# A change to a kernel

A Trainium2 kernel in raw Bass. Each change is traced through the code before it is run; then its result is given, and at the end why.

## The inputs

From the reference program:

~~~python
D_MODEL = 1024
BATCH = 1
SEQ = 1024
DEPTH = 1
ROPE_THETA = 10000.0
EPS = 1e-6
Q_BLOCK = 128
MLA_HEADS = 4
MLA_Q_RANK = 256
MLA_KV_RANK = 256
MLA_NOPE_DIM = 128
MLA_ROPE_DIM = 64
MLA_V_DIM = 128
DIFF_HEADS = 4
DIFF_QK_DIM = 64
DIFF_V_DIM = 2 * DIFF_QK_DIM
MIX_WIDTH = MLA_HEADS * MLA_V_DIM + DIFF_HEADS * DIFF_V_DIM
IN_SPLITS = (MLA_Q_RANK, MLA_KV_RANK, MLA_ROPE_DIM,
             DIFF_HEADS * 2 * DIFF_QK_DIM, DIFF_HEADS * 2 * DIFF_QK_DIM, DIFF_HEADS * DIFF_V_DIM)
IN_COLS = sum(IN_SPLITS)
N_GROUPS = 4
EXPERTS_PER_GROUP = 8
N_EXPERTS = N_GROUPS * EXPERTS_PER_GROUP
TOP_K = 2
D_EXPERT = 512
MOE_BLOCK = 128
CHUNK = 64
N_MIXERS = 2
CONV_WIDTH = 3
N_HEADS = 16
HEAD_DIM = D_MODEL // N_HEADS
LEFT_CHUNKS = 8
BAND = (LEFT_CHUNKS + 1) * CHUNK
MAX_REL_DIST = 256
N_REL = 2 * MAX_REL_DIST + 1
D_FF = (((8 * D_MODEL + 2) // 3 + 255) // 256) * 256
N_CONV_LAYERS = (DEPTH + N_MIXERS - 1) // N_MIXERS
N_ATTN_LAYERS = DEPTH // N_MIXERS
N_ADA = 6
def setup_inputs(seed=0):
    out = dict(first_inputs(seed))
    for name, value in second_inputs(seed + 1).items():
        if name != "x":
            out[name + "_2"] = value
    return out
def setup_inputs(seed=0):
    import zlib
    import numpy as np
    out = dict(_drawn_inputs(seed))
    spreads = {}
    factors = {'norm1_g': 8.0,
     'q_a_norm_g': 8.0,
     'w_q_up': 2.856,
     'kv_a_norm_g': 8.0,
     'lambda_q1': 8.0,
     'lambda_k1': 2.744,
     'lambda_q2': 200.0,
     'lambda_k2': 2.971,
     'subln_g': 8.0,
     'norm2_g': 4.373,
     'b_router_group': 8.0,
     'b_router_expert': 8.0,
     'norm_gains_2': 3.707}
    for name, (base, spread) in spreads.items():
        noise = np.random.default_rng([zlib.crc32(name.encode()), seed]).standard_normal(out[name].shape)
        drawn = base * np.exp(spread * noise) if base else spread * noise
        out[name] = __import__('jax').numpy.asarray(drawn.astype(out[name].dtype))
    for name, factor in factors.items():
        out[name] = (out[name] * factor).astype(out[name].dtype)
    return out
~~~

## The kernel

This version passes the check below. Parts that the changes do not touch are left out, as marked.

~~~python
from contextlib import ExitStack
import numpy as np
import concourse.bass as bass
from concourse import mybir
ALU = mybir.AluOpType
ACT = mybir.ActivationFunctionType
F32 = mybir.dt.float32
F32R = mybir.dt.float32r
U32 = mybir.dt.uint32
AX_X = mybir.AxisListType.X
ds = bass.ds
P = 128
T = 1024
D = 1024
NT = T // P
KD = D // P
HALF = 512
EPS = 1e-6
QR, KVR, NOPE, ROPE, VD = 256, 256, 128, 64, 128
# ... lines 20 to 42 left out
def sems(nc, g, names):
    made = [nc.alloc_semaphore(n) for n in names.split()]
    g.sems += made
    return made
def sum_columns(pe, out, acc, ones):
# ... lines 48 to 50 left out
def sum_rows(pe, out, acc, ones):
# ... lines 52 to 55 left out
def load_piece(eng, job, k, row, done):
    w, b, cond, section, at = job
# ... lines 58 to 62 left out
def add_piece(dve, job, k, row, acc, step):
    cond = job[2]
    if k == 0:
        o = dve.tensor_scalar(acc, row, cond[:, 0:1], None, ALU.mult)
    elif k < KD:
        o = dve.scalar_tensor_tensor(out=acc, in0=row, scalar=cond[:, k:k + 1], in1=acc, op0=ALU.mult, op1=ALU.add)
    else:
        o = dve.tensor_tensor(acc[0:1, :], acc[0:1, :], row[0:1, :], ALU.add)
    o.then_inc(step, 1)
PIECE = KD + 1
# ... lines 73 to 75 left out
def three_passes(pe, out, stat, mov, start, stop):
    for n, (i, j) in enumerate(((0, 0), (1, 0), (0, 1))):
        o = pe.matmul(out, stat[i], mov[j], start=start and n == 0, stop=stop and n == 2)
    return o
# ... lines 80 to 87 left out
def diff_attention(nc, g, a, h_t, h_at):
# ... lines 89 to 94 left out
    with ExitStack() as ctx:
# ... lines 96 to 110 left out
        x_in = (x_in0, x_in1, x_in2, x_in3, x_in4, x_in5, x_in6, x_in7)
        sec_in = (sec_in0, sec_in1, sec_in2, sec_in3, sec_in4, sec_in5, sec_in6, sec_in7)
        def sb(name, shape, dt=F32):
            return ctx.enter_context(nc.sbuf_tensor("ad_" + name, shape, dt))
# ... lines 115 to 118 left out
        raw, rot = [spare[:, j, :] for j in range(3)], spare[:, 3, :]
# ... lines 120 to 123 left out
        qt = [[x[:, j, :] for j in range(2)] for x in (even, odd)]
        kt = [[x[:, 2 + j, :] for j in range(2)] for x in (even, odd)]
# ... lines 126 to 138 left out
        ps = ctx.enter_context(nc.psum_tensor("ad_ps", [P, 2, T], F32))
        ptr = ctx.enter_context(nc.psum_tensor("ad_ptr", [P, NT, P], F32))
        po = ctx.enter_context(nc.psum_tensor("ad_po", [P, HALF], F32))
        pj = ctx.enter_context(nc.psum_tensor("ad_pj", [P, HALF], F32))
# ... lines 143 to 151 left out
        acc = nc.alloc_sbuf_tensor_at("m_acc", [P, 2, D], F32, offset=e0_at)
# ... lines 153 to 168 left out
        for j, group in enumerate(col_rows):
            at = 0
            for name, _, n in group:
                g.col[name] = g.vcol[:, j, at:at + n]
                at += n
# ... lines 174 to 176 left out
        halves = (slice(0, HALF), slice(HALF, T))
        def quad(s):
# ... lines 179 to 184 stand in the diff
            else:
                eng.wait_ge(proj, 2 * (c - LAT) + 2)
        with nc.Block(no_gpsimd_drain=True) as block:
# ... lines 188 to 196 left out
            def _(sp):
                def load(c):
                    if c >= 2:
                        sp.wait_ge(w_low, 2 * (c - 2) + 2)
                    c0 = 4 * P if c < LAT else col0[(c - LAT) % 3] + ((c - LAT) // 3) * P
# ... lines 202 to 221 left out
                for j, group in enumerate(col_rows):
                    at = 0
# ... lines 224 to 259 left out
            def _(pe):
# ... lines 261 to 275 left out
                def section(i):
                    pe.wait_ge(part, KD * (i + 1))
                    sum_columns(pe, pcol[:, i * KD:(i + 1) * KD], acc[:, i, :], g.ones).then_inc(pcol_done, 1)
                def latents():
# ... lines 280 to 282 left out
                    for k in range(KD):
                        pe.wait_ge(lw_low, k + 1)
                        pe.wait_ge(h_low, k + 1)
                        for c in range(4):
                            for hf in range(2):
                                to = (ps[:, c, halves[hf]] if c < 2 else pss[:, halves[hf]] if c == 2 else (pj, po)[hf][:])
# ... lines 289 to 292 left out
                def shared_latent():
                    pe.wait_ge(lat_raw, 1)
                    for hf in range(2):
                        for k in range(KD):
                            if hf == 0 and k % 4 == 0:
                                pe.wait_ge(w_low, k // 4 + 1)
                            o = three_passes(pe, ps[0:ROPE, 0, halves[hf]], [v[:, k, 0:ROPE] for v in w], [v[:, k, halves[hf]] for v in h_t],
# ... lines 300 to 303 left out
                            pe.wait_ge(lat_raw, 3)
                            sum_squares(0)
# ... lines 306 to 317 stand in the diff
                            between()
                    o.then_inc(proj, 1)
# ... lines 320 to 393 left out
            def _(act):
                def w_leading(c, p):
# ... lines 396 to 404 left out
                    part, m = slice(4 * p, 4 * p + 4), width(c)
                    act.activation(w[0][:, part, 0:m], raw_w[:, c % 2, part, 0:m], ACT.Copy).then_inc(w_high, 1)
# ... lines 407 to 413 left out
                def evict(c, hf):
                    n, j = c // 3, c % 3
                    act.wait_ge(proj, 2 * c + hf + 1)
                    if n and j < 2:
# ... lines 418 to 424 stand in the diff
                        act.wait_ge(lat_out, 32)
                    act.activation((qt, kt)[j][n % 2][0], raw[j], ACT.Copy).then_inc(qk_high, 1)
# ... lines 427 to 552 left out
            def _(dve):
# ... lines 554 to 558 left out
                def w_rest_part(c, p):
                    if c >= CHUNKS:
                        return
                    part, m = slice(4 * p, 4 * p + 4), width(c)
# ... lines 563 to 770 left out
def mla_attention(nc, g, a, finished, jobs):
    scale = float(QH) ** -0.5
    STEPS = HEADS * NT
    FIRST = (("pe", 0), ("pe", 1), ("q", 0), ("q", 1), ("v", 0), ("v", 1), ("k", 0), ("k", 1))
# ... lines 775 to 783 left out
    place = {job: n for n, job in enumerate(order)}
    def lows(n):
        return sum(1 for job in order[:n] if job[0] in "qkt")
    with ExitStack() as ctx:
# ... lines 788 to 792 left out
        def sb(name, shape, dt=F32):
            return ctx.enter_context(nc.sbuf_tensor("am_" + name, shape, dt))
# ... lines 795 to 797 left out
        acc = sb("macc", [P, D])
        pieces = PIECE * len(jobs)
        w = [sb(f"w{j}", [P, 2, QH + KVH], F32R) for j in range(2)]
        qraw = sb("qraw", [ROPE, T])
        rot = sb("rot", [ROPE, T])
        vraw = sb("vraw", [P, T])
        shared = nc.alloc_sbuf_tensor_at("am_qk0", [P, 4, T], F32R, offset=g.dmix_at)
        qt = [[shared[:, j, :] for j in range(2)], [sb(f"qt{j}", [P, T], F32R) for j in range(2)]]
        kt = [[shared[:, 2 + j, :] for j in range(2)], [sb(f"kt{j}", [P, T], F32R) for j in range(2)]]
# ... lines 807 to 815 left out
        ps = ctx.enter_context(nc.psum_tensor("am_ps", [P, 2, T], F32))
        ptr = ctx.enter_context(nc.psum_tensor("am_ptr", [P, NT, P], F32))
        po = ctx.enter_context(nc.psum_tensor("am_po", [P, HALF], F32))
        pj = ctx.enter_context(nc.psum_tensor("am_pj", [P, HALF], F32))
# ... lines 820 to 825 stand in the diff
            @block.gpsimd
            def _(pool):
                nc.clear_and_free_semaphores(finished)
                for t in range(2):
                    load_piece(pool, jobs[0], t, rows[t], part_in[t])
                for t in range(pieces):
                    i, k = t // PIECE, t % PIECE
                    cond, row = jobs[i][2], rows[t % 2]
                    pool.wait_ge(part_in[t % 2], 16 * (t // 2 + 1))
                    if t:
                        pool.wait_ge(step, t)
# ... lines 837 to 855 left out
            def _(sp):
# ... lines 857 to 877 left out
                for h in range(HEADS):
                    sp.dma_start(g.dmix[:, h, :], g.o_dram[h]).then_inc(g.o_in[h], 16)
# ... lines 880 to 895 stand in the diff
                    pj_free(place["t", h, hf])
                    pe.wait_ge(pj_out, place["v", h, 1] + 1)
                    for n in range(4):
                        o = pe.transpose(pj[:, n * P:(n + 1) * P], vraw[:, hf * HALF + n * P:hf * HALF + (n + 1) * P], g.ident[:])
                    o.then_inc(proj, 1)
                def ahead(job, h):
                    if job is None:
                        return
                    kind, hf = job
                    if kind == "t":
# ... lines 906 to 963 left out
            def _(act):
                def w_leading(n):
                    if n == 0:
                        act.wait_ge(g.mla_in, 32)
                    else:
                        act.wait_ge(w_in, 32 * n)
                        act.wait_ge(proj, place["k", n - 1, 1] + 1)
                    act.activation(w[0][:], raw_w[:], ACT.Copy).then_inc(w_high, 1)
                def evict(kind, n, hf):
                    at = place[kind, n, hf]
                    act.wait_ge(proj, at + 1)
# ... lines 975 to 991 stand in the diff
                        return
                    kind, hf = job
                    n = h if kind == "t" else h + 1
                    if n < HEADS:
                        evict(kind, n, hf)
                def pe_leading(n):
                    act.wait_ge(roped, n + 1)
                    act.activation(qpe[n % 2][0:ROPE, :], qraw[:], ACT.Copy).then_inc(pe_high, 1)
# ... lines 1000 to 1044 left out
            def _(dve):
                def w_rest(n):
                    dve.wait_ge(w_high, n + 1)
                    dve.tensor_tensor(w[1][:], raw_w[:], w[0][:].bitcast(F32), ALU.subtract).then_inc(w_low, 1)
                def rest(kind, n, hf):
                    dve.wait_ge(pj_out, place[kind, n, hf] + 1)
                    if kind == "t":
# ... lines 1052 to 1058 stand in the diff
                    kind, hf = job
                    n = h if kind == "t" else h + 1
                    if n < HEADS:
                        rest(kind, n, hf)
                def by_angles(n):
                    dve.wait_ge(swapped, 32 * (n + 1))
                    dve.tensor_tensor(qraw[:], qraw[:], g.cs[0:ROPE, 0, :], ALU.mult).then_inc(cos_done, 1)
                    dve.tensor_tensor(rot[:], rot[:], g.cs[0:ROPE, 1, :], ALU.mult).then_inc(sin_done, 1)
                def rope_sum(n):
                    dve.wait_ge(cos_done, n + 1)
                    dve.wait_ge(sin_done, n + 1)
                    dve.tensor_tensor(qraw[:], qraw[:], rot[:], ALU.add).then_inc(roped, 1)
# ... lines 1071 to 1125 left out
def attention_out(nc, g, a, mix_b, consts, load_router, w_in, b_in, jobs):
    with ExitStack() as ctx:
# ... lines 1128 to 1133 left out
        row_in, x_in, x_out = (row_in0, row_in1, row_in2), (x_in0, x_in1, x_in2), (x_out0, x_out1, x_out2)
        h_out, part_in, raw_in = (h_out0, h_out1), (part_in0, part_in1), (raw_in0, raw_in1)
        def sb(name, shape, dt=F32):
            return ctx.enter_context(nc.sbuf_tensor("po_" + name, shape, dt))
        wr, br = consts[0:2]
        raw, dmix = g.raw, g.dmix
# ... lines 1140 to 1149 left out
        acc = sb("macc", [P, 2, D])
# ... lines 1151 to 1157 left out
        halves = (slice(0, HALF), slice(HALF, D))
        def bank(n):
            return n if n < 4 else n % 2
# ... lines 1161 to 1476 left out
    def sb(name, shape):
        return where.enter_context(nc.sbuf_tensor("r_" + name, shape, F32, side="right"))
# ... lines 1479 to 1491 left out
        step, ex, prefix, done, gated, spread, table, known, listed, owners, owned = sems(nc, g, "r_step r_ex r_prefix r_done r_gated r_spread r_table r_known r_listed "
                                                                                             "r_owners r_owned")
        def sb(name, shape, dt=F32):
            return ctx.enter_context(nc.sbuf_tensor("r_" + name, shape, dt))
# ... lines 1496 to 1668 left out
def experts(nc, g, a, finished, ahead):
    PIECES, RAW, CUT = 12, E_RAW, 6
    with ExitStack() as ctx:
# ... lines 1672 to 1675 left out
        y_out, got, raw_in, idx_ready = (y_out0, y_out1), g.e_got, g.e_raw_in, g.e_idx_ready
        def sb(name, shape, dt=F32):
            return ctx.enter_context(nc.sbuf_tensor("e_" + name, shape, dt))
        raw, idx, xg = g.e_raw, g.e_idx, g.e_xg
# ... lines 1680 to 1682 left out
        at = sb("at", [P, FE])
# ... lines 1684 to 1688 left out
        py = ctx.enter_context(nc.psum_tensor("e_py", [P, D], F32))
# ... lines 1690 to 1692 left out
        y_rows = g.y_dram.rearrange("(n p) d -> n p d", p=P)
# ... lines 1694 to 1701 left out
        with nc.Block(no_gpsimd_drain=True) as block:
# ... lines 1703 to 1802 left out
            def _(dve):
# ... lines 1804 to 1823 left out
                def step(j, b, r):
# ... lines 1825 to 1856 left out
            def _(act):
# ... lines 1858 to 1877 left out
                def step(j, b):
# ... lines 1879 to 1913 left out
                store_y(2 * m, 0)
                store_y(2 * m + 1, 1)
# ... lines 1916 to 1922 stand in the diff
                 "asked raw_in0 raw_in1 raw_in2 high low used c_out u_done t1 t2 t3 freed y_high y_low halo "
                 "part_in0 part_in1 step sec_ps sec_out")
        (sums, col_out, ab, x_out, rows_in0, rows_in1, rows_in2, rows_in3, first, added, x_sq, x_root, x_inv, normed, n_sq,
         n_root, n_inv, unit_done, turned, full_done, h_high, h_low,
         asked, raw_in0, raw_in1, raw_in2, high, low, used, c_out, u_done, t1, t2, t3, freed, y_high, y_low, halo,
         part_in0, part_in1, step, sec_ps, sec_out) = sems(nc, g, " ".join("s_" + s for s in names.split()))
        raw_in, part_in = (raw_in0, raw_in1, raw_in2), (part_in0, part_in1)
# ... lines 1930 to 1936 stand in the diff
        full = nc.alloc_sbuf_tensor_at("s_full", [P, 2, HALF], F32, offset=full_at)
        u = sb("u", [P, T + 2])
        t = nc.alloc_sbuf_tensor_at("s_t", [P, 2, T], F32, offset=g.gate_at)
        ss = sb("ss", [P, 6, NT])
        ps = [ctx.enter_context(nc.psum_tensor(f"s_ps{i}", [P, 1, T], F32)) for i in range(3)]
        pm = ctx.enter_context(nc.psum_tensor("s_pm", [P, D], F32))
        pieces = PIECE * len(jobs)
        to = [(g.gate2[:, 0, :], True), (g.mod2[:, 1, 0:KD], False), (g.mod2[:, 1, KD:], False), (g.gate2[:, 1, :], True)]
# ... lines 1945 to 1947 left out
        halves = (slice(0, HALF), slice(HALF, T))
        def unit(n):
# ... lines 1950 to 1955 left out
        with nc.Block(no_gpsimd_drain=True) as block:
            @block.sync
            def _(sp):
                sp.wait_ge(rows_in[0], 32)
                for j, s in enumerate(order):
                    sp.dma_start(raw[:, j], w_v[:, :, s, 0:P]).then_inc(raw_in[j], 16)
# ... lines 1962 to 1964 left out
                with sp.Fori(1, KD) as f:
                    for j, s in enumerate(order):
# ... lines 1967 to 1972 stand in the diff
                for n in range(NT):
                    if n >= 4:
# ... lines 1975 to 1980 left out
                for t in range(2):
                    load_piece(pool, jobs[0], t, parts[:, t, :], part_in[t])
                for t in range(2, pieces):
                    pool.wait_ge(step, t - 1)
                    load_piece(pool, jobs[t // PIECE], t % PIECE, parts[:, t % 2, :], part_in[t % 2])
            @block.tensor
            def _(pe):
# ... lines 1988 to 2006 left out
                def product(f, j, h):
                    pe.wait_ge(low, 3 * f + j + 4)
                    if j == 0:
                        pe.wait_ge(c_out, f + 1)
                    elif j == 1:
# ... lines 2012 to 2014 left out
                    for k in range(KD):
                        o = three_passes(pe, ps[j][:, 0, halves[h]], [x[:, j, k, :] for x in w], [x[:, k, halves[h]] for x in h_t],
                                         k == 0, k == KD - 1)
                    if h == 1:
                        o.then_inc(used, 1)
                def section(i):
# ... lines 2021 to 2027 stand in the diff
                    sum_columns(pe, ps[2][:, 0, i * KD:(i + 1) * KD], parts[:, i, :], g.ones).then_inc(sums, 1)
# ... lines 2029 to 2031 left out
                pe.wait_ge(low, 6)
# ... lines 2033 to 2043 left out
                for j in range(3):
                    for k in range(4, KD):
# ... lines 2046 to 2056 stand in the diff
                def leading(f, j):
                    act.wait_ge(raw_in[j], 16 * f + 16)
                    act.wait_ge(used, 3 * f + j + 1)
                    act.activation(w[0][:, j], raw[:, j], ACT.Copy).then_inc(high, 1)
# ... lines 2061 to 2096 left out
                def section(i):
                    act.wait_ge(sec_ps, i + 1)
                    act.activation(to[i][0], pm[:, 0:(D if to[i][1] else KD)], ACT.Copy).then_inc(sec_out, 1)
# ... lines 2100 to 2130 left out
                scaled(7)
                for c in range(KD, 2 * KD):
# ... lines 2133 to 2139 stand in the diff
            def _(dve):
                dve.sem_inc(low, 3)
# ... lines 2142 to 2145 left out
                def rest(f, j):
                    dve.wait_ge(high, 3 * f + j + 1)
                    dve.tensor_tensor(w[1][:, j], raw[:, j], w[0][:, j].bitcast(F32), ALU.subtract).then_inc(low, 1)
                def add(n):
                    dve.wait_ge(rows_in[n % 4], 32 * (n // 4 + 1))
                    if n == 0:
                        dve.wait_ge(x_in, 16)
# ... lines 2153 to 2166 left out
                def split(c):
                    half, k = c // KD, c % KD
                    dve.wait_ge(full_done, c + 1)
                    dve.tensor_copy(h_t[0][:, k, halves[half]], full[:, c % 2, :]).then_inc(h_high, 1)
                    dve.wait_ge(h_high, c + 1)
                    dve.tensor_tensor(h_t[1][:, k, halves[half]], full[:, c % 2, :], h_t[0][:, k, halves[half]].bitcast(F32),
                                      ALU.subtract).then_inc(h_low, 1)
                def add_part(t):
                    i, k = t // PIECE, t % PIECE
# ... lines 2176 to 2192 stand in the diff
                    dve.scalar_tensor_tensor(out=t[:, 1, :], in0=u[:, 1:T + 1], scalar=cw[:, ds(KD + f, 1)],
                                             in1=t[:, 0, :], op0=ALU.mult, op1=ALU.add).then_inc(t2, 1)
# ... lines 2195 to 2218 stand in the diff
                dve.tensor_copy(g.b_col[:], g.mod2[:, 0, 0:8]).then_inc(ab, 1)
                add(0)
# ... lines 2221 to 2249 left out
                inverse(7)
                for c in range(KD, 2 * KD):
# ... lines 2252 to 2258 stand in the diff
    N1 = N0 + 7 * NS
    NH = NT // 2
    KH = KD // 2
    with ExitStack() as ctx:
        names = ("raw_in0 raw_in1 raw_in2 raw_in3 gain_in gg o_high o_low xr_in0 xr_in1 xr_in2 xr_in3 xs_out0 xs_out1 xs_out2 xs_out3 "
                 "done squared rooted inv scaled added xsq xroot xinv unit_done turned h_done ab "
                 "w_in0 w_in1 high low used b_high b_low t_made silu p1_out u2_done c11_done x_done u3_done c22_done c12_done c21_done "
                 "s_made s11 s12 acted")
        (raw_in0, raw_in1, raw_in2, raw_in3, gain_in, gg, o_high, o_low, xr_in0, xr_in1, xr_in2, xr_in3, xs_out0, xs_out1, xs_out2, xs_out3,
         done, squared, rooted, inv, scaled, added, xsq, xroot, xinv, unit_done, turned, h_done, ab,
         w_in0, w_in1, high, low, used, b_high, b_low, t_made, silu, p1_out, u2_done, c11_done, x_done, u3_done, c22_done, c12_done, c21_done,
         s_made, s11, s12, acted) = sems(nc, g, " ".join("w_" + s for s in names.split()))
# ... lines 2271 to 2273 left out
        raw_in, xr_in, xs_out = (raw_in0, raw_in1, raw_in2, raw_in3), (xr_in0, xr_in1, xr_in2, xr_in3), (xs_out0, xs_out1, xs_out2, xs_out3)
        w_in, a_out, d_in, a_in = (w_in0, w_in1), (a_out0, a_out1), (d_in0, d_in1), (a_in0, a_in1, a_in2, a_in3)
        def at(name, shape, offset, dt=F32):
            return nc.alloc_sbuf_tensor_at("w_" + name, shape, dt, offset=offset)
        o_at = []
        wo = []
        for j in range(2):
            o_at.append(nc.sbuf_base)
            wo.append(ctx.enter_context(nc.sbuf_tensor(f"w_out{j}", [P, KD, D], F32R)))
        e_at = nc.sbuf_base
        term = ctx.enter_context(nc.sbuf_tensor("w_term", [P, D], F32))
        xr01 = ctx.enter_context(nc.sbuf_tensor("w_xr", [P, 2, D], F32))
        unit = ctx.enter_context(nc.sbuf_tensor("w_unit", [P, D], F32))
        ring = [ctx.enter_context(nc.sbuf_tensor(f"w_ring{j}", [P, 7, KH, P], F32R)) for j in range(2)]
        raw_at = nc.sbuf_base
        raw = ctx.enter_context(nc.sbuf_tensor("w_raw", [P, 2, 2, KD, P], F32))
        o_raw = at("o_raw", [P, 4, D], raw_at)
        ss = ctx.enter_context(nc.sbuf_tensor("w_ss", [P, 12, NT], F32))
        act_rows = at("act", [P, 2, T], g.gate_at)
        xr = [xr01[:, 0, :], xr01[:, 1, :], act_rows[:, 0, :], act_rows[:, 1, :]]
        gr = g.gate2[:, 0, :]
        h = at("h", [P, KD, T], y_at[0])
        of = [at(f"o_full{j}", [P, KD, D], o_at[j]) for j in range(2)]
# ... lines 2297 to 2302 left out
        B11, B21 = pair_of(y_t[1], lo_half), pair_of(y_t[1], hi_half)
# ... lines 2304 to 2312 left out
        a_t = [[y_t[1][:, 4 + c, lo_half] for c in range(4)], [y_t[1][:, 4 + c, hi_half] for c in range(4)]]
# ... lines 2314 to 2317 left out
        rows = at("rows", [P, NT, D], y_at[0])
        ps = ctx.enter_context(nc.psum_tensor("w_ps", [P, 8, HALF], F32))
        w_up = a["ffn_w_gate_up_2"][0].rearrange("(k p) (s n) -> p s k n", p=P, s=2)
        w_down = a["ffn_w_down_2"][0].rearrange("(f p) n -> f p n", p=P)
# ... lines 2322 to 2327 stand in the diff
            return (7 * b + q) % 8
        def slot(n):
            return (n + 6) % 7
        def operand(n):
            if n < N0 or n >= N1:
                m = n if n < N0 else n - N1
                return raw[:, (m // 4) % 2, m % 2, back if m % 4 >= 2 else front, :]
            i, q = (n - N0) // 7, (n - N0) % 7
            return strassen_operand(i % 2, q)
        def strassen_operand(b, q):
            if q in (0, 1, 6):
                return raw[:, b, q // 6, front if q == 0 else back, :]
            return s_tmp[{3: 0, 2: 1, 4: 2, 5: 3}[q]]
        d_banks = ((2, 4), (4, 6), (6, 8), (0, 2))
# ... lines 2342 to 2352 stand in the diff
                    for u in range(2):
                        sp.dma_start(raw[:, b, u], w_up[:, u, :, ds(f * P, P)]).then_inc(w_in[b], 16)
                sp.wait_ge(o_low, KD)
# ... lines 2356 to 2364 left out
                for s in range(2, 4):
                    sp.wait_ge(low, 4 * (s - 1))
# ... lines 2367 to 2439 left out
            def _(pe):
# ... lines 2441 to 2510 left out
                for hh in range(2):
                    for f in range(KF):
# ... lines 2513 to 2515 left out
                        for m in range(NH):
                            if f == 0:
# ... lines 2518 to 2521 left out
                                elif m >= 2:
                                    pe.wait_ge(acted, KF + m - 1)
                            for c in range(2):
                                o = three_passes(pe, ps[:, d_banks[m][0] + c, :], [v[t % 4][:, m * P:(m + 1) * P] for v in a_t],
                                                 [v[t % 2][:, c * HALF:(c + 1) * HALF] for v in d_w], f == 0, f == KF - 1)
                            if f == KF - 1 and m < NH - 1:
                                o.then_inc(down, 1)
                        o.then_inc(d_used, 1)
# ... lines 2530 to 2537 stand in the diff
                        act.wait_ge(gg, 1)
# ... lines 2539 to 2542 left out
                    act.activation(unit[:].rearrange("p (c n) -> p c n", c=2), tile_ps(n), ACT.Square, accum_out=ss[:, 0, n:n + 1]).then_inc(squared, 1)
                    act.wait_ge(squared, n + 1)
                    act.activation(ss[:, 1, n:n + 1], ss[:, 0, n:n + 1], ACT.Sqrt, bias=g.eps[:], scale=1.0 / D).then_inc(rooted, 1)
                def x_square(n):
# ... lines 2547 to 2549 left out
                    to = tile_ps(n) if n else unit[:].rearrange("p (c n) -> p c n", c=2)
                    act.activation(to, xr[n % 4].rearrange("p (c n) -> p c n", c=2), ACT.Square, accum_out=ss[:, 3, n:n + 1]).then_inc(xsq, 1)
# ... lines 2552 to 2590 left out
                def pair(i, b, r):
# ... lines 2592 to 2597 left out
                    for q in range(2, 6):
                        next_leading(i + 1, 1 - b, q)
# ... lines 2600 to 2605 stand in the diff
                act.wait_ge(w_in[1], 32)
                for n in range(4, 7):
# ... lines 2608 to 2729 left out
                    out_square(1, m)
            @block.vector
# ... lines 2732 to 2738 stand in the diff
                    dve.wait_ge(inv, n + 1)
                    dve.scalar_tensor_tensor(out=term[:].rearrange("p (c n) -> p c n", c=2), in0=tile_ps(n), scalar=ss[:, 2, n:n + 1],
                                             in1=gr.rearrange("p (c n) -> p c n", c=2), op0=ALU.mult, op1=ALU.mult).then_inc(scaled, 1)
                    dve.wait_ge(scaled, n + 1)
                    dve.wait_ge(xr_in[n % 4], 16 * (n // 4 + 1))
                    dve.tensor_tensor(xr[n % 4], xr[n % 4], term[:], ALU.add).then_inc(added, 1)
# ... lines 2745 to 2747 left out
                def rest(n, to, src):
                    dve.wait_ge(high, n + 1)
                    dve.tensor_tensor(ring[1][:, to], src, ring[0][:, to].bitcast(F32), ALU.subtract).then_inc(low, 1)
# ... lines 2751 to 2806 left out
                dve.scalar_tensor_tensor(out=g.a_col[:], in0=g.mod2[:, 1, 8:16], scalar=1.0, in1=g.col["g2"], op0=ALU.add, op1=ALU.mult)
                dve.tensor_copy(g.b_col[:], g.mod2[:, 1, 0:8]).then_inc(ab, 1)
# ... lines 2809 to 2815 stand in the diff
                evict(0)
                evict(1)
# ... lines 2818 to 2935 left out
def build(nc, a, out, stop=None):
    g = Program()
    with ExitStack() as ctx:
        g.sems = []
        def sb(name, shape, dt=F32):
            return ctx.enter_context(nc.sbuf_tensor(name, shape, dt))
        g.ident = sb("ident", [P, P])
        g.ones = sb("ones", [P, P])
# ... lines 2944 to 2962 left out
        g.y_dram = nc.dram_tensor("y_rows", [Y_BLOCKS * P, D], F32, kind="Internal").ap()
        def pair(where, name, chunks):
            return [where.enter_context(nc.sbuf_tensor(f"{name}{j}", [P, chunks, T], F32R)) for j in range(2)]
        first_sections = [(a["w_ada"], a["b_ada"], g.cond[:, 0, :], 2 + n, n) for n in range(4)]
        second_sections = [(a["ada_w_2"], a["ada_b_2"], g.cond[:, 1, :], n, 4 + n) for n in range(6)]
        mixed = ExitStack()
        with ExitStack() as early:
            g.cs = early.enter_context(nc.sbuf_tensor("cos_sin", [P, 2, T], F32, side="right"))
            g.lat, g.lat_at = [], []
            for j in range(2):
                g.lat.append(early.enter_context(nc.sbuf_tensor(f"lat{j}", [P, 4, T], F32R, side="right")))
# ... lines 2974 to 2977 left out
            with ExitStack() as hidden:
                h_t, h_at = [], []
                for j in range(2):
                    h_t.append(hidden.enter_context(nc.sbuf_tensor(f"h1_{j}", [P, KD, T], F32R, side="right")))
                    h_at.append(nc.sbuf_top)
                diff_attention(nc, g, a, h_t, h_at)
            g.mix_a = [mixed.enter_context(nc.sbuf_tensor(f"mix_a{j}", [P, HEADS, T], F32R)) for j in range(2)]
            g.raw = mixed.enter_context(nc.sbuf_tensor("raw_rows", [P, 2, D], F32))
            g.dmix_at = nc.sbuf_base
            g.dmix = mixed.enter_context(nc.sbuf_tensor("dmix", [P, HEADS, T], F32))
            g.raw_in = [nc.alloc_semaphore(f"raw_in{k}") for k in range(2)]
            g.o_in = [nc.alloc_semaphore(f"o_in{h}") for h in range(HEADS)]
# ... lines 2990 to 2993 left out
        with ExitStack() as first:
            g.gate = first.enter_context(nc.sbuf_tensor("gate", [P, 2, D], F32, side="right"))
            g.gate_at = nc.sbuf_top
            mix_b = [mixed.enter_context(nc.sbuf_tensor(f"mix_b{j}", [P, HEADS, T], F32R)) for j in range(2)]
# ... lines 2998 to 3005 left out
            g.gate2 = ctx.enter_context(nc.sbuf_tensor("gate2", [P, 2, D], F32))
            held = ExitStack()
            parts = held.enter_context(nc.sbuf_tensor("section_rows", [P, 2, D], F32))
            fg_at = nc.sbuf_base
            acc = held.enter_context(nc.sbuf_tensor("section_sum", [P, D], F32))
            fg = nc.alloc_sbuf_tensor_at("final_gain", [P, D], F32, offset=fg_at)
            expert_in = ExitStack()
            g.e_raw = expert_in.enter_context(nc.sbuf_tensor("e_raw", [P, E_RAW, 2, FE], F32))
            g.e_idx = [expert_in.enter_context(nc.sbuf_tensor(f"e_idx{b}", [P, 1], U32)) for b in range(2)]
            g.e_xg = [expert_in.enter_context(nc.sbuf_tensor(f"e_xg{b}", [P, D], F32)) for b in range(2)]
            g.e_raw_in = [nc.alloc_semaphore(f"e_raw_in{r}") for r in range(E_RAW)]
            g.e_got = [nc.alloc_semaphore(f"e_got{b}") for b in range(2)]
            g.e_idx_ready = nc.alloc_semaphore("e_idx_ready")
# ... lines 3019 to 3024 left out
            x2_in, acc_in = sems(nc, g, "x2_in column_parts_in")
            def ahead(sp):
                sp.dma_start(g.x[:], g.x_dram.rearrange("(n p) d -> p n d", p=P)).then_inc(x2_in, 16)
                for i in range(2):
                    sp.dma_start(parts[:, i, :], g.acc_dram[4 + i]).then_inc(acc_in, 16)
                sp.dma_start(fg[:], a["final_norm_g"].partition_broadcast(P)).then_inc(acc_in, 16)
            with expert_in:
                experts(nc, g, a, finished, ahead)
            h_t, h_at = [], []
            for j in range(2):
                h_at.append(nc.sbuf_base)
                h_t.append(hidden.enter_context(nc.sbuf_tensor(f"h2_{j}", [P, KD, T], F32R)))
            room = nc.alloc_sbuf_tensor_at("h2_room", [P, KD, T], F32, offset=h_at[1])
            with x2:
                x_at = nc.sbuf_top
                y_rows = x2.enter_context(nc.sbuf_tensor("y_pairs", [P, 4, 2, D], F32, side="right"))
# ... lines 3041 to 3049 stand in the diff
    ang = inv.astype(np.float32)[:, None] * np.arange(T, dtype=np.float32)[None, :]
# ... lines 3051 to 3084 left out
~~~

## The check

Each version is built for the chip and then run in the instruction-level simulator with its race detector on. The run must end, and the outputs must be finite and agree with the reference within bounds. A version can fail by a data race, a semaphore race, a deadlock, NaN or inf, wrong values, a read of memory that it has not written, or a refusal by the build. The simulator fills memory that was never written with NaN and refuses most reads of bytes that still belong to an earlier tile. The race detector takes semaphore waits and drains, with what follows from them, as order. Queue order serves between TensorE's matmuls and transposes, except in the row-tile case below; on another engine it does not order a compute instruction's write after an earlier compute instruction's read, whatever the distance. It also counts as data races, when nothing orders them, two engines on one PSUM bank and 32-partition quadrant, reads included; two matmuls from different row tiles of one tiling mode into one bank and quadrant; and two Pool instructions in which different Q7 cores both read or both write the same 16 partitions, the cores being counted from each operand's start partition. A wait on an engine's compute instruction covers its earlier compute instructions. Most reads of SBUF or PSUM bytes last written under another tensor's name are refused, padding included.

## Change 1, to the kernel above

~~~diff
--- before.py
+++ after.py
@@ -179,6 +179,8 @@
             return slice((s % 4) * P, (s % 4 + 1) * P)
         def width(c):
             return ROPE if c == LAT - 1 else P
+        def projected(c, hf):
+            return (po if c < 3 and hf else pj)[:]
         def chunk_done(eng, c):
             if c < LAT:
                 eng.wait_ge(kproj, 1)
@@ -306,12 +308,14 @@
                     o.then_inc(kproj, 1)
                     sum_squares(1)
                 def project(c, hf, between=None):
-                    if 2 * c + hf:
+                    if c >= 3:
                         pe.wait_ge(pj_out, 2 * c + hf)
+                    elif c:
+                        pe.wait_ge(pj_out, 2 * c + hf - 1)
                     for k in range(KD):
                         if hf == 0 and k % 4 == 0:
                             pe.wait_ge(w_low, 2 * (LAT + c) + k // 4 + 1)
-                        o = three_passes(pe, pj[:], [x[:, k, :] for x in w], [x[:, k, halves[hf]] for x in h_t], k == 0, k == KD - 1)
+                        o = three_passes(pe, projected(c, hf), [x[:, k, :] for x in w], [x[:, k, halves[hf]] for x in h_t], k == 0, k == KD - 1)
                         if hf == 1 and k == 3:
                             o.then_inc(w_used, 1)
                         if k == 3 and between is not None:
@@ -418,7 +422,7 @@
                         act.wait_ge(qk_ready, 2 * (n - 1) + j + 1)
                     if n and j == 2:
                         act.wait_ge(vturned, n)
-                    act.activation(raw[j][:, halves[hf]], pj[:], ACT.Copy).then_inc(pj_out, 1)
+                    act.activation(raw[j][:, halves[hf]], projected(c, hf), ACT.Copy).then_inc(pj_out, 1)
                 def qk_leading(n, j):
                     act.wait_ge(roped, 2 * n + j + 1)
                     if n == 1:
@@ -820,6 +824,8 @@
         halves = (slice(0, HALF), slice(HALF, T))
         first_col = {"pe": NOPE, "q": 0, "k": QH, "v": QH + NOPE}
         latent = {"pe": 0, "q": 0, "k": 2, "v": 2}
+        def bank(n):
+            return (po if n < len(FIRST) and n % 2 else pj)[:]
         def quad(s):
             return slice((s % 4) * P, (s % 4 + 1) * P)
         with nc.Block(no_gpsimd_drain=True) as block:
@@ -880,16 +886,17 @@
             @block.tensor
             def _(pe):
                 def pj_free(n):
-                    if n:
-                        pe.wait_ge(pj_out, n)
-                        if lows(n):
-                            pe.wait_ge(pj_low, lows(n))
+                    before = n - 1 if n < len(FIRST) else n
+                    if before > 0:
+                        pe.wait_ge(pj_out, before)
+                        if lows(before):
+                            pe.wait_ge(pj_low, lows(before))
                 def project(kind, n, hf):
                     pj_free(place[kind, n, hf])
                     pe.wait_ge(w_low, n + 1)
                     m, c0 = (ROPE if kind == "pe" else P), first_col[kind]
                     for k in range(2):
-                        o = three_passes(pe, pj[0:m, :], [x[:, k, c0:c0 + m] for x in w],
+                        o = three_passes(pe, bank(place[kind, n, hf])[0:m, :], [x[:, k, c0:c0 + m] for x in w],
                                          [x[:, latent[kind] + k, halves[hf]] for x in g.lat], k == 0, k == 1)
                     o.then_inc(proj, 1)
                 def turn_v(h, hf):
@@ -975,17 +982,17 @@
                     if kind == "pe":
                         if n:
                             act.wait_ge(pe_low, n)
-                        to, src = qraw[:, halves[hf]], pj[0:ROPE, :]
+                        to, src = qraw[:, halves[hf]], bank(at)[0:ROPE, :]
                     elif kind == "v":
                         if n:
                             act.wait_ge(proj, place["t", n - 1, 1] + 1)
-                        to, src = vraw[:, halves[hf]], pj[:]
+                        to, src = vraw[:, halves[hf]], bank(at)
                     elif kind == "t":
                         if n:
                             act.wait_ge(pv_low, 2 * n)
                         to, src = v[0][:, 4 * hf:4 * hf + 4, :].rearrange("p n d -> p (n d)"), pj[:]
                     else:
-                        to, src = (qt if kind == "q" else kt)[n % 2][0][:, halves[hf]], pj[:]
+                        to, src = (qt if kind == "q" else kt)[n % 2][0][:, halves[hf]], bank(at)
                     act.activation(to, src, ACT.Copy).then_inc(pj_out, 1)
                 def ahead(job, h):
                     if job is None:
@@ -1052,7 +1059,7 @@
                         to = [x[:, 4 * hf:4 * hf + 4, :].rearrange("p n d -> p (n d)") for x in v]
                     else:
                         to = [x[:, halves[hf]] for x in (qt if kind == "q" else kt)[n % 2]]
-                    dve.tensor_tensor(to[1], pj[:], to[0].bitcast(F32), ALU.subtract).then_inc(pj_low, 1)
+                    dve.tensor_tensor(to[1], bank(place[kind, n, hf]), to[0].bitcast(F32), ALU.subtract).then_inc(pj_low, 1)
                 def ahead(job, h):
                     if job is None or job[0] not in "qkt":
                         return
@@ -1916,7 +1923,7 @@
                 for b in range(2):
                     act.wait_ge(y_out[b], 16 * m + 32)
                     act.sem_inc(all_done, 1)
-def combine_conv(nc, g, a, x_in, acc_in, parts, acc, fg, h_t, room, y_t, y, jobs):
+def combine_conv(nc, g, a, x_in, acc_in, parts, acc, fg, h_t, room, y_t, y, o_in, jobs):
     with ExitStack() as ctx:
         names = ("sums col_out ab x_out rows_in0 rows_in1 rows_in2 rows_in3 first added x_sq x_root x_inv normed n_sq n_root n_inv "
                  "unit_done turned full_done h_high h_low "
@@ -1930,7 +1937,10 @@
         rows_in = (rows_in0, rows_in1, rows_in2, rows_in3)
         def sb(name, shape, dt=F32):
             return ctx.enter_context(nc.sbuf_tensor("s_" + name, shape, dt))
+        accs = (acc, sb("macc", [P, D]))
+        o_early_at = nc.sbuf_base
         raw = sb("raw", [P, 3, KD, P])
+        o_early = nc.alloc_sbuf_tensor_at("out_w_early", [P, 3, D], F32, offset=o_early_at)
         w = [sb(f"w{j}", [P, 3, KD, P], F32R) for j in range(2)]
         full_at = nc.sbuf_base
         cc = sb("cc", [P, T])
@@ -1967,6 +1977,9 @@
                         sp.wait_ge(low, 3 * f + j + 1)
                         sp.sem_inc(asked, 1)
                         sp.dma_start(raw[:, j], w_v[:, :, s, ds(f * P, P)]).then_inc(raw_in[j], 16)
+                for k in range(3):
+                    sp.wait_ge(low, 3 * KD + k + 1)
+                    sp.dma_start(o_early[:, k, :], a["conv_w_out_2"][0][k * P:(k + 1) * P, :]).then_inc(o_in[k], 16)
                 sp.wait_ge(x_out, 16 * NT)
             @block.gpsimd
             def _(pool):
@@ -2021,7 +2034,7 @@
                     pe.wait_ge(step, PIECE * (i + 1))
                     if i:
                         pe.wait_ge(sec_out, i)
-                    (sum_rows if to[i][1] else sum_columns)(pe, pm, acc, g.ones).then_inc(sec_ps, 1)
+                    (sum_rows if to[i][1] else sum_columns)(pe, pm, accs[i % 2], g.ones).then_inc(sec_ps, 1)
                 pe.sem_inc(used, 3)
                 pe.wait_ge(acc_in, 48)
                 for i in range(2):
@@ -2046,11 +2059,12 @@
                         first_product(1, j, k)
                 for f in range(1, KD):
                     for j in range(3):
-                        if j == 1 and f % 2 == 0:
+                        if (f, j) in ((3, 1), (5, 1), (7, 1)):
                             section(f // 2 - 1)
+                        if (f, j) == (7, 2):
+                            section(3)
                         product(f, j, 0)
                         product(f, j, 1)
-                section(3)
             @block.scalar
             def _(act):
                 act.sem_inc(c_out, 1)
@@ -2133,7 +2147,7 @@
                     affine(c)
                 for f in range(KD):
                     chunk(f, f == KD - 1)
-                    if f and f % 2 == 0:
+                    if f in (3, 5, 7):
                         section(f // 2 - 1)
                 section(3)
             @block.vector
@@ -2176,17 +2190,19 @@
                     dve.wait_ge(part_in[t % 2], 16 * (t // 2 + 1))
                     if t:
                         dve.wait_ge(step, t)
-                    if k == 0 and i:
-                        dve.wait_ge(sec_ps, i)
-                    add_piece(dve, jobs[i], k, parts[:, t % 2, :], acc[:], step)
+                    if k == 0 and i >= 2:
+                        dve.wait_ge(sec_ps, i - 1)
+                    add_piece(dve, jobs[i], k, parts[:, t % 2, :], accs[i % 2][:], step)
                 def chunk(f, last):
-                    part = PIECE * (f // 2) + 4 * (f % 2)
+                    def part(t):
+                        if not last:
+                            add_part(5 * f + t)
                     dve.wait_ge(c_out, f + 2)
                     if not last:
                         rest(f + 1, 0)
                     dve.wait_ge(used, 3 * f + 5)
                     dve.tensor_tensor(u[:, 2:], cc[:], ps[1][:, 0, :], ALU.mult).then_inc(u_done, 1)
-                    add_part(part)
+                    part(0)
                     dve.wait_ge(u_done, f + 2)
                     dve.tensor_scalar(t[:, 0, :], u[:, 0:T], cw[:, ds(f, 1)], None, ALU.mult).then_inc(t1, 1)
                     dve.wait_ge(t1, f + 1)
@@ -2195,24 +2211,25 @@
                     dve.wait_ge(t2, f + 1)
                     dve.scalar_tensor_tensor(out=t[:, 0, :], in0=u[:, 2:T + 2], scalar=cw[:, ds(2 * KD + f, 1)],
                                              in1=t[:, 1, :], op0=ALU.mult, op1=ALU.add).then_inc(t3, 1)
-                    add_part(part + 1)
+                    part(1)
                     dve.wait_ge(t3, f + 1)
                     if not last:
                         rest(f + 1, 1)
                     dve.wait_ge(used, 3 * f + 6)
                     dve.tensor_tensor(t[:, 1, :], t[:, 0, :], ps[2][:, 0, :], ALU.mult).then_inc(freed, 1)
-                    if f % 2:
-                        add_part(part + 2)
+                    part(2)
                     dve.wait_ge(freed, f + 2)
                     if not last:
                         rest(f + 1, 2)
                     if f == 0:
                         dve.wait_ge(x_out, 16 * NT)
                     dve.tensor_copy(y_t[0][:, ds(f, 1), :], t[:, 1:2, :]).then_inc(y_high, 1)
-                    add_part(part + 2 + f % 2)
+                    part(3)
                     dve.wait_ge(y_high, f + 1)
                     dve.tensor_tensor(y_t[1][:, ds(f, 1), :], t[:, 1:2, :], y_t[0][:, ds(f, 1), :].bitcast(F32), ALU.subtract).then_inc(y_low, 1)
-                    add_part(part + 3 + f % 2)
+                    part(4)
+                    if f == KD - 2:
+                        part(5)
                     dve.wait_ge(y_low, f + 1)
                 dve.wait_ge(col_out, 1)
                 dve.scalar_tensor_tensor(out=g.a_col[:], in0=g.mod2[:, 0, 8:16], scalar=1.0, in1=g.col["g0"], op0=ALU.add, op1=ALU.mult)
@@ -2252,7 +2269,8 @@
                     split(c)
                 for f in range(KD):
                     chunk(f, f == KD - 1)
-def conv_out_ffn(nc, g, a, y_t, y_at, out):
+    return o_early
+def conv_out_ffn(nc, g, a, y_t, y_at, o_in, o_early, out):
     NC = 2
     NS = KF - NC
     N0 = 4 * NC
@@ -2322,6 +2340,8 @@
         w_out = a["conv_w_out_2"][0]
         out_rows = out[0].rearrange("(n p) d -> p n d", p=P)
         x_v = g.x_dram.rearrange("(n p) d -> n p d", p=P)
+        def out_raw(k):
+            return o_early[:, k, :] if k < 3 else o_raw[:, (k - 3) % 4, :]
         def tile_ps(n):
             return ps[:, 2 * (n % 3):2 * (n % 3) + 2, :]
         def bank(b, q):
@@ -2342,11 +2362,11 @@
         with nc.Block(no_gpsimd_drain=True) as block:
             @block.sync
             def _(sp):
-                sp.dma_start(unit[:], a["norm_gains_2"][0, 1].partition_broadcast(P)).then_inc(gain_in, 16)
-                for k in range(KD):
-                    if k >= 4:
+                for k in range(3, KD):
+                    if k >= 7:
                         sp.wait_ge(o_low, k - 3)
-                    sp.dma_start(o_raw[:, k % 4, :], w_out[k * P:(k + 1) * P, :]).then_inc(raw_in[k % 4], 16)
+                    sp.dma_start(o_raw[:, (k - 3) % 4, :], w_out[k * P:(k + 1) * P, :]).then_inc(raw_in[(k - 3) % 4], 16)
+                sp.dma_start(term[:], a["norm_gains_2"][0, 1].partition_broadcast(P)).then_inc(gain_in, 16)
                 for n in range(4):
                     sp.dma_start(xr[n], x_v[n]).then_inc(xr_in[n], 16)
                 def load_pair(s, f, b):
@@ -2530,8 +2550,11 @@
             @block.scalar
             def _(act):
                 def out_high(k):
-                    act.wait_ge(raw_in[k % 4], 16 * (k // 4 + 1))
-                    act.activation(wo[0][:, k, :], o_raw[:, k % 4, :], ACT.Copy).then_inc(o_high, 1)
+                    if k < 3:
+                        act.wait_ge(o_in[k], 16)
+                    else:
+                        act.wait_ge(raw_in[(k - 3) % 4], 16 * ((k - 3) // 4 + 1))
+                    act.activation(wo[0][:, k, :], out_raw(k), ACT.Copy).then_inc(o_high, 1)
                 def square(n):
                     act.wait_ge(done, n + 1)
                     if n == 0:
@@ -2600,6 +2623,7 @@
                     silu_second(i)
                 for k in range(KD):
                     out_high(k)
+                act.wait_ge(o_low, 3)
                 act.wait_ge(w_in[0], 32)
                 for n in range(4):
                     leading(n, slot(n), operand(n))
@@ -2732,7 +2756,7 @@
             def _(dve):
                 def out_low(k):
                     dve.wait_ge(o_high, k + 1)
-                    dve.tensor_tensor(wo[1][:, k, :], o_raw[:, k % 4, :], wo[0][:, k, :].bitcast(F32), ALU.subtract).then_inc(o_low, 1)
+                    dve.tensor_tensor(wo[1][:, k, :], out_raw(k), wo[0][:, k, :].bitcast(F32), ALU.subtract).then_inc(o_low, 1)
                 def evict(n):
                     dve.wait_ge(rooted, n + 1)
                     dve.reciprocal(ss[:, 2, n:n + 1], ss[:, 1, n:n + 1]).then_inc(inv, 1)
@@ -2809,7 +2833,7 @@
                 for k in range(KD):
                     out_low(k)
                 dve.wait_ge(gain_in, 16)
-                dve.tensor_tensor(gr, gr, unit[:], ALU.mult).then_inc(gg, 1)
+                dve.tensor_tensor(gr, gr, term[:], ALU.mult).then_inc(gg, 1)
                 dve.wait_ge(gg, 1)
                 for n in range(7):
                     rest(n, slot(n), operand(n))
@@ -3041,9 +3065,10 @@
                 y_at = (x_at, nc.sbuf_top)
                 y_t = [nc.alloc_sbuf_tensor_at(f"y2_{j}", [P, KD, T], F32R, offset=y_at[j]) for j in range(2)]
                 with hidden:
-                    combine_conv(nc, g, a, x2_in, acc_in, parts, acc, fg, h_t, room, y_t, y_rows, second_sections[2:6])
+                    o_in = sems(nc, g, "out_w_in0 out_w_in1 out_w_in2")
+                    o_early = combine_conv(nc, g, a, x2_in, acc_in, parts, acc, fg, h_t, room, y_t, y_rows, o_in, second_sections[2:6])
                 held.close()
-                conv_out_ffn(nc, g, a, y_t, y_at, out)
+                conv_out_ffn(nc, g, a, y_t, y_at, o_in, o_early, out)
 def constants():
     half = ROPE // 2
     inv = np.float32(10000.0) ** (-np.arange(0, ROPE, 2, dtype=np.float32) / np.float32(ROPE))
~~~

### Trace

1. The hunks, in order.
- diff_attention: `projected` sends hf=1 of c<3 to `po`; `project` waits on `pj_out` relaxed; ACT `evict` reads `projected`.
- mla_attention: `bank(n)` sends odd jobs below 8 to `po`; `pj_free` relaxed; PE, ACT and DVE use `bank`.
- combine_conv: second accumulator `s_macc`; `out_w_early` [P,3,D] aliased on `s_raw`; three SP loads on `o_in`; `section` calls moved on PE and ACT; `add_part` rescheduled, `sec_ps` wait relaxed.
- conv_out_ffn: `out_raw(k)`; loads k=3..7 into `o_raw`; gain goes to `term`; new `act.wait_ge(o_low, 3)`.
- build: three semaphores `o_in`, `o_early` passed on.

2. diff `project`. Job n=2c+hf; even jobs below 6 use `pj`, odd ones `po`. Job 2 waits `pj_out`>=1 (job 0 evicted), job 3 waits 2 (job 1 evicted), job 5 waits 4. Job 6 (c=3) waits 6, so job 5's read of `po` precedes it. Job 1 has no `pj_out` wait: is `po` free of `latents()` data? `latents` writes `(pj, po)[hf]` for c=3. `pe.wait_ge(lat_raw, 3)` inside `shared_latent` is the candidate; which evictions raise `lat_raw`, and the first attention write of `po`, are in lines left out. `po` and `pj` are [P,512] fp32, one bank each, so the matmul output is legal and ACT and PE sit on different banks.

3. mla `pj_free`. FIRST is pe0,pe1,q0,q1,v0,v1,k0,k1, taken as jobs 0..7. Job 2 (`pj`): before=1, `pj_out`>=1. Job 4 (`pj`): before=3, `pj_out`>=3, lows(3)=1, the DVE read of q0. Job 5 (`po`): lows(4)=2, q1. Job 7 (`po`): before=6, v1 evicted. Job 8: before=8, `pj_out`>=8, lows(8)=4, both banks drained before any later job. The "t" jobs lie at 8 or beyond, so `bank` in DVE `rest` returns `pj`, matching `turn_v`. ACT and DVE on one bank are kept apart by `dve.wait_ge(pj_out, place+1)`.

4. Part schedule. pieces=9*4=36. Chunks f=0..6 issue parts 5f..5f+4, which is 0..34, and f=6 adds part(5)=35. All 36 come once and in order, so `dve.wait_ge(step, t)` holds its meaning. Sections end at parts 8 (f=1), 17 (f=3, part 2), 26 (f=5, part 1), 35 (f=6).

5. Accumulator reuse. Part 18 (i=2, chunk 3, part(3)) waits `sec_ps`>=1, section 0 having read `accs[0]`. Part 27 (i=3, chunk 5, part(2)) waits `sec_ps`>=2 for `accs[1]`. `s_macc` is first written by part 9's `tensor_scalar` (k==0), before any read. `sum_rows` now receives `accs[i % 2]`, the same kind of tensor as `acc`.

6. Can the moved sections deadlock?
- PE section(0) at (3,1) needs `step`>=9, met in DVE chunk 1. Then `sec_ps`=1 arrives before product(3,1), which DVE chunk 3 waits for (`used`>=14); part 18 passes.
- PE section(1) at (5,1) needs `step`>=18 (chunk 3) and `sec_out`>=1 (ACT after chunk 3). Part 27 follows `used`>=21, later than this section.
- PE section(2) at (7,1), index 7//2-1=2, needs `step`>=27 and `sec_out`>=2 (ACT after chunk 5).
- PE section(3) at (7,2) needs `step`>=36 (end of DVE chunk 6, which needs `used`>=24, product(6,2), and `high` up to 24) and `sec_out`>=3, which ACT gives after `chunk(7, True)`. If ACT's chunk 7 waited for product(7,2) (`used`>=27) this would be a cycle. With last=True no `leading(8, j)` exists, since `raw_in[j]` never reaches 144; of the products of f=7, the `cc` eviction needs product(7,0) only. Its body is left out. On the printed lines no cycle forms.

7. The SP loads into `o_early`. `raw` is 3*8*128*4=12288 bytes a partition; `o_early` is 3*1024*4=12288, slot k over `raw[:, k]`. `low` starts at 3, and `rest(f, j)` raises it to 3f+j+4; `rest(7, k)` gives 25+k. The wait is `3 * KD + k + 1`=25+k. `rest(7, k)` waited `high`>=22+k, so ACT's read of `raw[:, k]` is covered too, and through it the last DMA into that slot. Nothing reads `s_raw` afterwards. This write is ordered.

8. Where `o_early` lies when conv_out_ffn runs. Let B be the left base at `parts`. `parts` 8 KiB and `acc` 4 KiB end at B+12. `expert_in` has closed, so `h2_0`, `h2_1` take B+12..B+76 KiB. `macc` takes B+76..80, so `o_early` is B+80..92. After `hidden` and `held` close, conv_out_ffn starts at B: `wo[0]` B..32, `wo[1]` 32..64, `term` 64..68, `xr01` 68..76, `unit` 76..80, `ring[0]` (7*4*128*4=14336 bytes) 80..94. This takes no left allocation in the omitted lines 3019 to 3024 and none between; `x2` appears to be on the right side. So `o_early` lies inside `ring[0]`, and before `o_raw` at B+108.

9. Who writes B+80..92 first? `leading` writes `ring[0]` on ACT. The new `act.wait_ge(o_low, 3)` precedes it and covers DVE `out_low(0..2)`. ACT's own reads in `out_high(0..2)` are covered as well, since `out_low(2)` waited `o_high`>=3. `rest` writes `ring[1]` at B+94 and beyond, outside `o_early`. The early DMAs into `term` (64..68) and `xr01` (68..76) stay below B+80. If the layout were 4 KiB lower, `unit` would overlap; its first printed write is `square(0)` on ACT, after the same wait. The bytes were last written under `out_w_early` and are read under that name. The DMAs cross the block end, and `act.wait_ge(o_in[k], 16)` closes them; DVE inherits that through `o_high`. Whether `o_in` is cleared between the blocks is not printed.

10. `o_raw` ring. k=3..6 fill slots 0..3 with `raw_in` at 16; k=7 reuses slot 0, ACT waits `raw_in[0]`>=16*(1+1)=32. SP waits `o_low`>=4, which is `out_low(3)`, the reader of slot 0. One DMA is in flight per semaphore. `sp.wait_ge(o_low, KD)` still guards the aliased `raw`.

11. Gain in `term`. DVE waits `gain_in`>=16, reads `term`, then `dve.wait_ge(gg, 1)` orders the later `evict` write of `term` after that read. `unit` is now first written by `square(0)` as an output.

12. Space. `macc` adds 4 KiB in combine_conv. Left use there is about 76+4+12+24+4+4 KiB above B, and the right holds two 32 KiB tensors, with `gate`; B is not printed, so the total cannot be formed. Three more semaphores count against the 256 on the core, of which some are reserved.

13. Weighing. No fault is certain on the printed lines. The open points are job 1's write of `po` in diff_attention, ACT's `chunk(7, True)` against section(3), and the layout in step 8. The riskiest new access is the read of `o_early` inside `ring[0]`'s bytes, closed by `act.wait_ge(o_low, 3)`. The forecast is a pass.

Verdict before the run: it passes the check (chance of passing: 72 in 100).

### Result

The version passed the check. It also gave the right result on a Trainium2 chip.

## Why change 1 passed

A near version read memory that it had not written, or went out of bounds:

~~~text
RuntimeError: Attempt to read data for sbuf tensor w_o_early_11220 (id: 192) accessed memory that's potentially conflicting with
  - s_raw (line 1939, 
~~~

From that version to this one:

~~~diff
--- before.py
+++ after.py
@@ -1941,4 +1941,5 @@
         o_early_at = nc.sbuf_base
         raw = sb("raw", [P, 3, KD, P])
+        o_early = nc.alloc_sbuf_tensor_at("out_w_early", [P, 3, D], F32, offset=o_early_at)
         w = [sb(f"w{j}", [P, 3, KD, P], F32R) for j in range(2)]
         full_at = nc.sbuf_base
@@ -1979,5 +1980,5 @@
                 for k in range(3):
                     sp.wait_ge(low, 3 * KD + k + 1)
-                    sp.dma_start(raw[:, k].rearrange("p k q -> p (k q)"), a["conv_w_out_2"][0][k * P:(k + 1) * P, :]).then_inc(o_in[k], 16)
+                    sp.dma_start(o_early[:, k, :], a["conv_w_out_2"][0][k * P:(k + 1) * P, :]).then_inc(o_in[k], 16)
                 sp.wait_ge(x_out, 16 * NT)
             @block.gpsimd
@@ -2269,6 +2270,6 @@
                 for f in range(KD):
                     chunk(f, f == KD - 1)
-    return o_early_at
-def conv_out_ffn(nc, g, a, y_t, y_at, o_in, o_early_at, out):
+    return o_early
+def conv_out_ffn(nc, g, a, y_t, y_at, o_in, o_early, out):
     NC = 2
     NS = KF - NC
@@ -2306,5 +2307,4 @@
         raw = ctx.enter_context(nc.sbuf_tensor("w_raw", [P, 2, 2, KD, P], F32))
         o_raw = at("o_raw", [P, 4, D], raw_at)
-        o_early = at("o_early", [P, 3, D], o_early_at)
         ss = ctx.enter_context(nc.sbuf_tensor("w_ss", [P, 12, NT], F32))
         act_rows = at("act", [P, 2, T], g.gate_at)
@@ -3067,7 +3067,7 @@
                 with hidden:
                     o_in = sems(nc, g, "out_w_in0 out_w_in1 out_w_in2")
-                    o_early_at = combine_conv(nc, g, a, x2_in, acc_in, parts, acc, fg, h_t, room, y_t, y_rows, o_in, second_sections[2:6])
+                    o_early = combine_conv(nc, g, a, x2_in, acc_in, parts, acc, fg, h_t, room, y_t, y_rows, o_in, second_sections[2:6])
                 held.close()
-                conv_out_ffn(nc, g, a, y_t, y_at, o_in, o_early_at, out)
+                conv_out_ffn(nc, g, a, y_t, y_at, o_in, o_early, out)
 def constants():
     half = ROPE // 2
~~~

The riskiest place is the hand-over of the first three row blocks of `conv_w_out_2` from combine_conv to conv_out_ffn. They land in the 12288 bytes a partition that `s_raw` occupies (3*8*128*4, equal to 3*1024*4).

The deciding rule is the check's: most reads of SBUF or PSUM bytes last written under another tensor's name are refused. The near version loaded through `raw[:, k].rearrange("p k q -> p (k q)")`, so the bytes belonged to `s_raw`, and then read them through a new alias, `at("o_early", [P, 3, D], o_early_at)`. The message names that pair: a read of `w_o_early_11220` conflicting with `s_raw`. The reader is likely `out_high(0)`; the message does not name it.

This version creates one tensor, `nc.alloc_sbuf_tensor_at("out_w_early", [P, 3, D], F32, offset=o_early_at)`, writes it with `sp.dma_start(o_early[:, k, :], ...)` and hands the same object on with `return o_early`. Writer and reader carry one name.

The ordering is the same in both versions: `sp.wait_ge(low, 3 * KD + k + 1)` (25+k, `rest(7, k)`) before the load, `act.wait_ge(o_in[k], 16)` before the read, `act.wait_ge(o_low, 3)` before `leading`. Addresses and waits match, so the near fault is one of naming only; the near version on a chip: not run.

The trace in hindsight. Step 9 decided it: "last written under `out_w_early` and are read under that name", together with the count 25+k in step 7. 

Among the steps resting on left-out lines: step 2 (job 1's write of `po`, the `lat_raw` increments), step 3 (the list `order`, from which the jobs of `FIRST` are taken as 0..7), step 6 (the body of ACT's `chunk(7, True)`), step 8 (no left-side allocation in omitted lines, `x2` on the right), step 9 (`o_in` not cleared between blocks) and step 12 (space).

The pass settles that no race on `po` was reported, section(3) forms no cycle, `o_in` survives the block end and the space fits. It does not confirm the exact offsets of step 8.

To carry over. When a load is moved into an earlier stage and lands in bytes borrowed from another tensor, check that the DMA writes through the same tensor object that the later stage reads, not through the lender's name. Check also that a wait on the last reader precedes the next owner's first write.
